# A change to a kernel

A Trainium2 kernel in Tile. Each change is traced through the code before it is run; then its result is given, and at the end why.

## The inputs

From the reference program:

~~~python
D_MODEL = 1024
BATCH = 1
SEQ = 256
DEPTH = 2
CHUNK = 64
Q_BLOCK = 128
EPS = 1e-6
NEG = -1e30
FOX_HEADS = 4
FOX_DIM = 64
DIFF_HEADS = 4
DIFF_QK = 64
DIFF_V = 2 * DIFF_QK
MLA_HEADS = 4
MLA_NOPE = 64
MLA_ROPE = 32
MLA_V = 64
MLA_Q_RANK = 256
MLA_KV_RANK = 128
ROPE_THETA = 10000.0
D_FF = 2816
CONV_W = 3
MIX_WIDTH = FOX_HEADS * FOX_DIM + DIFF_HEADS * DIFF_V + MLA_HEADS * MLA_V
IN_SIZES = (FOX_HEADS * FOX_DIM, FOX_HEADS * FOX_DIM, FOX_HEADS * FOX_DIM, FOX_HEADS,
            DIFF_HEADS * 2 * DIFF_QK, DIFF_HEADS * 2 * DIFF_QK, DIFF_HEADS * DIFF_V,
            MLA_Q_RANK, MLA_KV_RANK, MLA_ROPE)
IN_COLS = sum(IN_SIZES)
RET_HEAD_DIM = 128
RET_WIDTH = D_MODEL // 2
RET_HEADS = RET_WIDTH // RET_HEAD_DIM
HGRN_HEAD_DIM = 128
HGRN_WIDTH = D_MODEL - RET_WIDTH
HGRN_HEADS = HGRN_WIDTH // HGRN_HEAD_DIM
MIX_WIDTH_2 = RET_WIDTH + HGRN_WIDTH
IN_WIDTHS = [RET_WIDTH] * 4 + [HGRN_WIDTH] * 5
IN_COLS_2 = sum(IN_WIDTHS)
RET_CHUNK = 128
HGRN_CHUNK = 64
def setup_inputs(seed=0):
    out = dict(first_inputs(seed))
    for name, value in second_inputs(seed + 1).items():
        if name != "x":
            out[name + "_2"] = value
    return out
def setup_inputs(seed=0):
    import zlib
    import numpy as np
    out = dict(_drawn_inputs(seed))
    spreads = {}
    factors = {'q_norm_g': 8.0,
     'kv_norm_g': 6.026,
     'ret_norm_g_2': 3.542,
     'hgrn_norm_g_2': 3.692,
     'lower_bounds_2': 5.873,
     'norm2_g_2': 2.732,
     'final_norm_g_2': 2.824}
    for name, (base, spread) in spreads.items():
        noise = np.random.default_rng([zlib.crc32(name.encode()), seed]).standard_normal(out[name].shape)
        drawn = base * np.exp(spread * noise) if base else spread * noise
        out[name] = __import__('jax').numpy.asarray(drawn.astype(out[name].dtype))
    for name, factor in factors.items():
        out[name] = (out[name] * factor).astype(out[name].dtype)
    return out
~~~

## The kernel

This version passes the check below. Parts that the changes do not touch are left out, as marked.

~~~python
import math
from contextlib import ExitStack
import numpy as np
import concourse.bass as bass
import concourse.tile as tile
from concourse import mybir
from concourse._compat import with_exitstack
F32 = mybir.dt.float32
F32R = mybir.dt.float32r
U8 = mybir.dt.uint8
AF = mybir.ActivationFunctionType
OP = mybir.AluOpType
AX = mybir.AxisListType
PSUM = bass.MemoryType.PSUM
T = 256
D = 1024
KD = D // 128
DFF = 2816
# ... lines 19 to 24 stand in the diff
def host_constants():
    f = np.float32
    c = {}
    p = np.arange(128)
    t = np.arange(T)
    c["ident"] = np.eye(128, dtype=f)
# ... lines 31 to 56 left out
    c["iota32"] = np.broadcast_to(np.arange(32, dtype=f), (128, 32))
    return {k: np.ascontiguousarray(v) for k, v in c.items()}
def halves(n=2):
    return [(slice(i * 128, i * 128 + 128)) for i in range(n)]
def interleave(dense, chain):
# ... lines 62 to 68 stand in the diff
        active = [g for g in active if next(g, StopIteration) is not StopIteration]
# ... lines 70 to 76 stand in the diff
    def __init__(self, ctx, tc, a):
        self.ctx, self.tc, self.nc, self.a = ctx, tc, tc.nc, a
        self.C = self.pool(ctx, "consts")
        self.S = self.pool(ctx, "small", 8)
        self.pa = self.pool(ctx, "pacc", 4, space=PSUM)
        self.pm = self.pool(ctx, "pmm", 4, space=PSUM)
        self.n = 0
    def pool(self, ctx, name, bufs=1, **kw):
        return ctx.enter_context(self.tc.tile_pool(name=name, bufs=bufs, reuse_waits="tile", **kw))
    def nm(self, s):
        self.n += 1
        return f"{s}_{self.n}"
    def til(self, P, shape, tag, bufs=1, dt=F32):
        return P.tile(shape, dt, tag=tag, name=self.nm(tag), bufs=bufs)
    def acc(self):
        return self.pa.tile([128, 512], F32, tag="acc", name=self.nm("acc"))
    def mm(self):
        return self.pm.tile([128, 512], F32, tag="mm", name=self.nm("mm"))
    def small(self, n, tag="sm"):
        return self.S.tile([128, n], F32, tag=f"{tag}{n}", name=self.nm("sm"))
    def col(self, r):
        return self.pc[:, r:r + 1]
    def ring(self, ctx, name, size, **kw):
        self.RAW, self.ring_size, self.ring_next = self.pool(ctx, name, **kw), size, 0
    def raw(self, src, kc, n):
        t = self.RAW.tile([128, kc, n], F32, tag=f"raw{self.ring_next % self.ring_size}", name=self.nm("raw"))
# ... lines 103 to 111 stand in the diff
            h, l = (self.W.tile([128, u, n], F32R, tag=f"w{(self.w_next + j) % self.w_size}", name=self.nm("w" + "hl"[j]))
                    for j in range(2))
            self.w_next += 2
            r = raw[:, i * u:i * u + u]
            nc.scalar.copy(h, r)
            nc.vector.tensor_sub(l, r, h.bitcast(F32))
            parts.append((h, l))
        return lambda k: (parts[k // u][0][:, k % u], parts[k // u][1][:, k % u])
    def split_x(self, h, l, src, scale=None):
        nc = self.nc
        if scale is None:
            nc.scalar.copy(h, src)
            nc.vector.tensor_sub(l, src, h.bitcast(F32))
        else:
            nc.scalar.activation(h, src, AF.Copy, scale=scale)
            nc.vector.scalar_tensor_tensor(l, src, scale, h.bitcast(F32), OP.mult, OP.subtract)
    def mm_T(self, out, w, ft, x, kc=8):
        nc = self.nc
        for k in range(kc):
            wh, wl = w(k)
            xh, xl = x(k)
# ... lines 133 to 136 left out
    def mm_tok(self, out, x, m, w, c0, n, start, stop):
        nc = self.nc
        (wh, wl), (xh, xl) = w, x
        a, b = xh[:, m * 128:m * 128 + 128], xl[:, m * 128:m * 128 + 128]
        nc.tensor.matmul(out, lhsT=a, rhs=wh[:, c0:c0 + n], start=start, stop=False)
        nc.tensor.matmul(out, lhsT=a, rhs=wl[:, c0:c0 + n], start=False, stop=False)
        nc.tensor.matmul(out, lhsT=b, rhs=wh[:, c0:c0 + n], start=False, stop=stop)
    def item_T(self, w_in, c0, X, done):
        def run(w):
            ps = self.acc()
# ... lines 147 to 155 stand in the diff
                    acc.extend(self.acc() for m in range(2))
                for k in range(4):
                    for m in range(2):
# ... lines 159 to 213 stand in the diff
        self.x = C.tile([128, 2, D], F32, name="x_res")
        for m in range(2):
            nc.sync.dma_start(self.x[:, m], a["x"][0, m * 128:m * 128 + 128, :])
        self.ident = C.tile([128, 128], F32, name="ident")
        nc.sync.dma_start(self.ident, a["ident"])
# ... lines 219 to 233 left out
    def const(self, P, name, shape, dt=F32):
# ... lines 235 to 237 left out
    def setup_a(self, P):
# ... lines 239 to 243 left out
        self.tri = self.const(P, "tri", [128, 2, T])
        self.fmask = self.const(P, "fmask", [128, 384])
# ... lines 246 to 249 left out
        fb = a["fgate_b"]
        self.fb = P.tile([128, 2, 4], F32, name="fgate_b")
        q.dma_start(self.fb, bass.AP(tensor=fb.tensor, offset=fb.offset, ap=[[0, 128], [4, 2], [1, 4]]))
        pr = P.tile([128, 2, 2, 64], F32, name="lam_pr")
# ... lines 254 to 270 left out
        ps = self.mm()
        for l in range(2):
            crow = self.X.tile([44, 4, 128], F32, tag="xs", name=self.nm("crow"))
# ... lines 274 to 279 left out
    def softmax(self, A, ps, bias, tag):
# ... lines 281 to 285 left out
        for m, (c, n) in enumerate(((0, 128), (128, 256))):
            nc.vector.tensor_tensor_reduce(ns[:, c:c + n], ps[:, c:c + n], bias[:, c:c + n], -1.0, BIG,
                                           OP.add, OP.min, accum_out=mx[:, m:m + 1])
            nc.scalar.activation(p[:, c:c + n], ns[:, c:c + n], AF.Exp, bias=mx[:, m:m + 1], scale=-1.0,
                                 accum_out=rs[:, m:m + 1])
        return p, rs
    def transpose_p(self, A, p):
        nc = self.nc
        ps = self.mm()
        for b in range(3):
            nc.tensor.transpose(ps[:, b * 128:b * 128 + 128], p[:, b * 128:b * 128 + 128], self.ident)
        pt = self.til(A, [128, 384], "pt", 3)
        nc.scalar.copy(pt, ps[:, :384])
        return pt
# ... lines 300 to 306 stand in the diff
        def pair(k0):
            if k0 not in o_pairs:
                o_pairs[k0] = (self.til(self.X, [128, 2, T], "oh", 3, F32R), self.til(self.X, [128, 2, T], "ol", 3, F32R))
            return o_pairs[k0]
        wq = tile_([128, 2, 384], "wq")
        nc.sync.dma_start(wq, a["w_uq"][i].rearrange("(k p) c -> p k c", p=128))
        wkv = tile_([128, 4, 2, 64], "wkv")
        nc.sync.dma_start(wkv, a["w_ukv"][i].rearrange("p (h a d) -> p h a d", h=4, a=2))
        cq, ckv = tile_([128, 2, 256], "cq"), tile_([128, 2, 128], "ckv")
# ... lines 316 to 319 left out
        vm, qs = tile_([128, 2, 256], "vm"), tile_([128, 2, 4, 96], "qs")
        def latent_in(acc):
# ... lines 322 to 324 left out
            ss = self.small(4, "ss")
            for m in range(2):
                nc.scalar.activation(cq[:, m], acc[m][:, 0:256], AF.Square, scale=1.0 / 16, accum_out=ss[:, m:m + 1])
                nc.scalar.activation(ckv[:, m], acc[m][:, 256:384], AF.Square, scale=128.0 ** -0.5,
                                     accum_out=ss[:, 2 + m:3 + m])
            ms = self.small(4)
# ... lines 331 to 336 left out
        def latent():
# ... lines 338 to 350 left out
            for m in range(2):
# ... lines 352 to 355 left out
                pv = ps[:, :384].rearrange("p (h d) -> p h d", h=4)
# ... lines 357 to 377 left out
        dq, dk = tile_([128, 4, T], "dq"), tile_([128, 4, T], "dk")
        dv = tile_([128, 2, 512], "dv")
        def to_sb(dst, scale):
            return lambda ps: nc.scalar.activation(dst.rearrange("p a b -> p (a b)"), ps, AF.Copy, scale=scale)
        def dv_in(acc):
            for m in range(2):
# ... lines 384 to 397 stand in the diff
                        nc.scalar.activation(dst[b, 2 * ft + j], ps[b, ft * T:ft * T + T], AF.Copy, scale=scale)
# ... lines 399 to 405 stand in the diff
            nc.vector.tensor_scalar(z, z, 0.0, None, OP.min)
            nc.vector.tensor_sub(nlf, e, z)
            wc = self.til(self.X, [128, 2, 4, 128], "xs")
            nc.gpsimd.memset(wc, 0.0)
            for s in range(2):
                for pr in range(2):
                    for j in range(2):
                        base, b = 64 * (1 - j), s * 2 + pr
# ... lines 414 to 420 stand in the diff
                        nc.tensor.matmul(ps[:, :T], lhsT=wc[:, m, s * 2 + pr], rhs=self.tri[:, m], start=m == 0,
                                         stop=m == 1)
                    for j in range(2):
                        b = slice(64 * (1 - j), 64 * (1 - j) + 64)
                        nc.vector.tensor_copy(dst[b, 2 * pr + j], ps[b, :T])
        def attend(k0, pr, q, k, bias, v):
            hs = (2 * pr, 2 * pr + 1)
            sm = []
            for h in hs:
                ps = self.mm()
                nc.tensor.matmul(ps[:, 0:128], lhsT=q(h)[:, 0:128], rhs=k(h)[:, 0:128], start=True, stop=True)
                nc.tensor.matmul(ps[:, 128:384], lhsT=q(h)[:, 128:256], rhs=k(h), start=True, stop=True)
                sm.append(self.softmax(A, ps, bias, "0"))
            yield
            pts = []
            for p, rs in sm:
                ri = self.small(2)
                nc.vector.reciprocal(ri, rs)
                for m, (c, n) in enumerate(QT):
                    nc.vector.tensor_scalar(p[:, c:c + n], p[:, c:c + n], ri[:, m:m + 1], None, OP.mult)
                pts.append(self.transpose_p(A, p))
            yield
            po = self.mm()
            for kb in range(2):
                for j, h in enumerate(hs):
                    nc.tensor.matmul(po[64 * j:64 * j + 64, kb * 128:T], lhsT=v(kb, h),
                                     rhs=pts[j][:, 2 * kb * 128:2 * kb * 128 + T - kb * 128],
                                     start=kb == 0, stop=kb == 1, tile_position=(0, 64 * j))
            oh, ol = pair(k0)
            self.split_x(oh[:, pr], ol[:, pr], po[:, :T])
        def attend_diff(h):
# ... lines 452 to 475 left out
            ss = self.small(2, "ss")
            od = tile_([128, 2, 128], "od", 2)
            for m in range(2):
                nc.scalar.activation(od[:, m], po[:, m * 128:m * 128 + 128], AF.Square, scale=128.0 ** -0.5,
                                     accum_out=ss[:, m:m + 1])
            nc.vector.tensor_copy(od.rearrange("p a b -> p (a b)"), po[:, :T])
            ms = self.small(2)
# ... lines 483 to 485 left out
            for m in range(2):
                nc.vector.tensor_scalar(od[:, m], od[:, m], r[:, m:m + 1], None, OP.mult)
            ps = self.mm()
            for m in range(2):
                nc.tensor.transpose(ps[:, m * 128:m * 128 + 128], od[:, m], self.ident)
            oh, ol = pair(2 + h // 2 * 2)
# ... lines 492 to 510 stand in the diff
            return self.split_w(w[k0 * 128:k0 * 128 + 256, :].rearrange("(k p) c -> p k c", p=128), 2, D)
        def item(j):
            last = j == len(order) - 2
            ks = order[j:] if last else order[j:j + 1]
            def run(ws):
# ... lines 516 to 522 stand in the diff
        prods = [((h[:, k], l[:, k]), w(k)) for (h, l), w in blocks for k in range(2)]
        if not last:
            for j, (x, w) in enumerate(prods):
                for m in range(2):
                    for n in range(2):
                        self.mm_tok(acc[m][n], x, m, w, n * 512, 512, first and j == 0, False)
# ... lines 529 to 535 left out
    def rope_a_apply(self, A, dst, src, which, m, nh):
        nc = self.nc
        tab = self.rope_a[:, which, m]
        bc = lambda c0, n: tab[:, None, c0:c0 + n].to_broadcast([128, nh, n])
        t = self.til(A, [128, nh, 32], f"rope{nh}", 2)
        nc.vector.tensor_tensor(t[:, :, 0:16], src[:, :, 16:32], bc(32, 16), OP.mult)
        nc.vector.tensor_tensor(t[:, :, 16:32], src[:, :, 0:16], bc(48, 16), OP.mult)
        nc.vector.tensor_tensor(dst, src, bc(0, 32), OP.mult)
        nc.vector.tensor_add(dst, dst, t)
# ... lines 545 to 558 stand in the diff
                y.append(self.til(A, [128, 2, T], f"y{s}", 2))
                for j in range(2):
                    ft = s * 22 + b * 2 + j
                    cw = lambda r: self.cv[:, i, r, ft:ft + 1]
                    pj, yj = ps[s][:, j * T:j * T + T], y[s][:, j]
                    nc.scalar.activation(yj, pj, AF.Identity, bias=cw(3), scale=cw(2))
# ... lines 565 to 573 left out
        def weights(b):
            return self.split_w(w_down[b * 256:b * 256 + 256, :].rearrange("(k p) c -> p k c", p=128), 2, D)
        H = {}
        for b in range(NB):
            H[b] = up(b)
            if b >= LAG:
                self.tok_block(acc, [(H.pop(b - LAG), weights(b - LAG))], b == LAG, False)
        for b in range(NB - LAG, NB - 2):
            self.tok_block(acc, [(H.pop(b), weights(b))], False, False)
        self.tok_block(acc, [(H[b], weights(b)) for b in (NB - 2, NB - 1)], False, True)
    def final_norm(self, P, g):
        nc = self.nc
# ... lines 586 to 592 stand in the diff
    def setup_b(self, P):
        nc = self.nc
        self.rope_b = self.const(P, "rope_b", [128, 2, T])
        self.perm = self.const(P, "perm", [128, 128])
        self.decay = self.const(P, "decay", [128, 4, 384])
        self.iota32 = self.const(P, "iota32", [128, 32])
# ... lines 599 to 617 left out
        self.lb = P.tile([128, 4], F32, name="lb")
        nc.vector.tensor_add(self.lb, e[:, 0], e[:, 1])
        nc.vector.tensor_sub(self.lb, self.lb, e[:, 0])
        self.omlb = P.tile([128, 4], F32, name="omlb")
        nc.vector.tensor_scalar(self.omlb, self.lb, -1.0, 1.0, OP.mult, OP.add)
# ... lines 623 to 629 stand in the diff
        o_pairs = {}
        def pair(k0):
            if k0 not in o_pairs:
# ... lines 633 to 639 stand in the diff
        def f_in(d, half):
# ... lines 641 to 651 stand in the diff
            return done
        def q_in(half):
            hs = slice(2 * half, 2 * half + 2)
            def done(ps):
                sg = tile_([128, 512], "sg", 2)
# ... lines 657 to 664 stand in the diff
            return bass.AP(tensor=zz.tensor, offset=zz.offset,
                           ap=[list(zz.ap[0]), [step + 4 * T, 2], [2 * step, n // (2 * step)], [1, step]])
        def recurrence():
            for m in range(2):
                ps = self.mm()
# ... lines 670 to 673 left out
            for j in range(7):
# ... lines 675 to 678 left out
                for m in range(2):
                    ps = self.mm()
                    for h in range(4):
                        nc.tensor.matmul(iv(ps[:, h * 128:h * 128 + 128]), lhsT=KC[:, h, TS[m]],
                                         rhs=zview(ZQ, h * T + m * 128, 128, h_), start=True, stop=True)
                    nc.vector.copy_predicated(AT[:, m, :, TS[m]],
# ... lines 685 to 701 stand in the diff
                for h in range(4):
                    nc.tensor.matmul(ps[:, h * 128:h * 128 + 128], lhsT=ZK[:, m, h, TS[m]],
                                     rhs=ZQ[:, 1 - m, h, TS[1 - m]], start=True, stop=True)
                nc.scalar.copy(AT[:, m, :, TS[1 - m]], ps.rearrange("p (h t) -> p h t", h=4))
        def recurrence_out():
            o.append(self.til(self.X, [128, 2, 512], "xs"))
            for m in range(2):
# ... lines 709 to 713 left out
                ss = self.small(1, "ss")
                nc.scalar.activation(o[0][:, m], ph, AF.Square, scale=512.0 ** -0.5, accum_out=ss)
                ms = self.small(1)
# ... lines 717 to 720 left out
        def recurrence_gate():
            for m in range(2):
                nc.vector.tensor_mul(o[0][:, m], o[0][:, m], val["hg"][:, m])
            yield
            for pr in range(2):
                ps = self.mm()
                oh, ol = pair(4 + 2 * pr)
                for j in range(2):
                    for m in range(2):
# ... lines 730 to 739 stand in the diff
                nc.tensor.matmul(sw, lhsT=self.perm, rhs=raw, start=True, stop=True)
                bc = lambda r: self.rope_b[:, None, r].to_broadcast([128, 2, T])
                tmp = tile_([128, 2, T], "tmp", 2)
                nc.vector.tensor_tensor(tmp, sw.rearrange("p (h t) -> p h t", h=2), bc(1), OP.mult)
                nc.vector.tensor_tensor(dst, raw.rearrange("p (h t) -> p h t", h=2), bc(0), OP.mult)
                nc.vector.tensor_add(dst, dst, tmp)
            return done
        def copy_in(name, tag):
            def done(acc):
                dst = val[name] = tile_([128, 2, 512], tag)
                for m in range(2):
                    nc.scalar.copy(dst[:, m], acc[m])
            return done
        def silu_in(name, tag):
            def done(acc):
                dst = val[name] = tile_([128, 2, 512], tag)
                for m in range(2):
                    nc.scalar.activation(dst[:, m], acc[m], AF.Sigmoid)
                    nc.vector.tensor_mul(dst[:, m], dst[:, m], acc[m])
            return done
# ... lines 760 to 766 stand in the diff
                                        self.decay[:, h, 128 - 128 * s:384 - 128 * s], OP.mult)
            yield
            po = self.mm()
            for m in range(2):
                for s in range(2):
                    nc.tensor.matmul(po[:, m * 128:m * 128 + 128], lhsT=ra[:, s, TS[m]],
                                     rhs=val["rv"][:, s, h * 128:h * 128 + 128], start=s == 0, stop=s == 1)
            ss = self.small(2, "ss")
            od = tile_([128, 2, 128], "od", 2)
            for m in range(2):
                nc.scalar.activation(od[:, m], po[:, m * 128:m * 128 + 128], AF.Square, scale=128.0 ** -0.5,
                                     accum_out=ss[:, m:m + 1])
            ms = self.small(2)
            nc.vector.tensor_scalar(ms, ss, EPS, None, OP.add)
            r = self.rpow(ms, 2)
            for m in range(2):
                nc.vector.scalar_tensor_tensor(od[:, m], po[:, m * 128:m * 128 + 128], r[:, m:m + 1],
                                               val["rg"][:, m, h * 128:h * 128 + 128], OP.mult, OP.mult)
            yield
            ps = self.mm()
            for m in range(2):
# ... lines 788 to 822 stand in the diff
        lT = A.tile([16, T], F32, tag="wk", name=self.nm("lT"))
        nc.vector.tensor_copy(lT, lp[0:16, :T])
        lp = self.mm()
        for m in range(2):
            nc.tensor.transpose(lp[:, m * 16:m * 16 + 16], lT[:, TS[m]], self.ident[:16, :16])
        lv = lp[:, :32].rearrange("p (m e) -> p m e", m=2)
        nmx = self.small(2, "mx")
        nc.vector.tensor_reduce(nmx, lv, AX.X, OP.max, negate=True)
# ... lines 831 to 837 left out
        ps = self.mm()
# ... lines 839 to 849 left out
        ps = self.mm()
# ... lines 851 to 893 left out
        for g in range(4):
            G = [self.acc() for n in range(2)]
            U = [self.acc() for n in range(2)]
            for k in range(KD):
                rows = slice(k * 128, k * 128 + 128)
                xl = lambda e: xe[:, k, (4 * g + e) * 32:(4 * g + e) * 32 + 32]
# ... lines 900 to 916 left out
            for n in range(2):
                nc.scalar.copy(ye[:, n * 512:n * 512 + 512], Y[n])
            for m in range(2):
                for n in range(2):
                    ps = self.mm()
                    nc.tensor.matmul(ps, lhsT=gt[:, g, TS[m]], rhs=ye[:, n * 512:n * 512 + 512], start=True, stop=True)
# ... lines 923 to 928 stand in the diff
        nc = self.nc
        self.setup()
        with ExitStack() as sw:
            self.weight_pools(sw, "a")
            with ExitStack() as s:
                CA = self.pool(s, "consts_a")
                for i in range(2):
                    with ExitStack() as s2:
                        A = self.pool(s2, f"mix_a{i}")
                        self.X = self.pool(s2, f"mix_ax{i}")
                        self.mixer_a(i, A, CA)
                    with ExitStack() as s2:
                        A = self.pool(s2, f"ff_a{i}")
                        self.X = self.pool(s2, f"ff_ax{i}")
                        self.ff_a(i, A)
# ... lines 944 to 951 stand in the diff
            self.weight_pools(sw, "b")
            self.run_mixer_b(1)
        self.run_experts(1)
        with ExitStack() as s2:
            self.final_norm(self.pool(s2, "norm_b"), self.a["final_norm_g_2"])
# ... lines 957 to 993 left out
~~~

## The check

Each version is built for the chip and then run in the instruction-level simulator with its race detector on. The run must end, and the outputs must be finite and agree with the reference within bounds. A version can fail by a data race, a semaphore race, a deadlock, NaN or inf, wrong values, a read of memory that it has not written, or a refusal by the build. The simulator fills memory that was never written with NaN and refuses most reads of bytes that still belong to an earlier tile. Tile gives a tile its slot at its first write; tiles of one tag take their slots in the order in which the code first writes them, while other ready work may be reordered; a deadlock over slots is found when the kernel is built. The race detector takes semaphore waits and drains, with what follows from them, as order. Queue order serves between TensorE's matmuls and transposes, except in the row-tile case below; on another engine it does not order a compute instruction's write after an earlier compute instruction's read, whatever the distance. It also counts as data races, when nothing orders them, two engines on one PSUM bank and 32-partition quadrant, reads included; two matmuls from different row tiles of one tiling mode into one bank and quadrant; and two Pool instructions in which different Q7 cores both read or both write the same 16 partitions, the cores being counted from each operand's start partition. A wait on an engine's compute instruction covers its earlier compute instructions. Most reads of SBUF or PSUM bytes last written under another tensor's name are refused, padding included.

## Change 1, to the kernel above

~~~diff
--- before.py
+++ after.py
@@ -19,6 +19,7 @@
 NEG = -1e30
 EPS = 1e-6
 BIG = 3.0e38
+FENCE = (1, 4)
 R_LN1, R_LN2, R_DIFF, R_QN, R_KVN = 0, 16, 32, 34, 38
 R_N1, R_N2, R_RET, R_HGRN, R_LB = 40, 56, 72, 80, 88
 N_ROWS = 96
@@ -62,7 +63,7 @@
     active, step, ready = [], 0, None
     chain = list(chain)
     if dense:
-        ready = dense[0][0]()
+        ready = dense[0][0](0)
     while step < len(dense) or active or chain:
         active = [g() for n, g in chain if n == step] + active
         chain = [(n, g) for n, g in chain if n > step]
@@ -70,7 +71,7 @@
         if step < len(dense):
             now = ready
             if step + 1 < len(dense):
-                ready = dense[step + 1][0]()
+                ready = dense[step + 1][0](step + 1)
             dense[step][1](now)
         step += 1
 class Net:
@@ -103,9 +104,16 @@
         self.ring_next += 1
         self.nc.sync.dma_start(t, src)
         return t
-    def split_w(self, src, kc, n):
+    def split_w(self, src, kc, n, step=0):
         nc = self.nc
         raw = self.raw(src, kc, n)
+        with ExitStack() as st:
+            if FENCE[0] <= step < FENCE[1]:
+                for ins in self.fence:
+                    st.enter_context(self.tc.issue_after(ins))
+            return self.split_parts(raw, kc, n)
+    def split_parts(self, raw, kc, n):
+        nc = self.nc
         u = kc // 2
         parts = []
         for i in range(2):
@@ -147,9 +155,13 @@
             for ft in range(2):
                 self.mm_T(ps[:, ft * T:ft * T + T], w, ft, X)
             done(ps)
-        return [(lambda: self.split_w(w_in[:, c0:c0 + 256].rearrange("(k p) c -> p k c", p=128), 8, 256), run)]
-    def items_tok(self, w_in, c0, n, X, done):
+        return [(lambda step: self.split_w(w_in[:, c0:c0 + 256].rearrange("(k p) c -> p k c", p=128), 8, 256, step),
+                 run)]
+    def items_tok(self, w_in, c0, n, X, done, whole=False):
         acc = []
+        def weights(kk, step):
+            return self.split_w(w_in[kk * 512:kk * 512 + 512, c0:c0 + n].rearrange("(k p) c -> p k c", p=128), 4, n,
+                                step)
         def item(kk):
             def run(w):
                 if kk == 0:
@@ -159,55 +171,69 @@
                         self.mm_tok(acc[m][:, :n], X(kk * 4 + k), m, w(k), 0, n, kk + k == 0, kk * 4 + k == 7)
                 if kk == 1:
                     done(acc)
-            return (lambda: self.split_w(w_in[kk * 512:kk * 512 + 512, c0:c0 + n]
-                                         .rearrange("(k p) c -> p k c", p=128), 4, n), run)
-        return [item(0), item(1)]
-    def proj_T(self, w_in, c0, X):
-        out = []
-        interleave(self.item_T(w_in, c0, X, out.append), [])
-        return out[0]
-    def proj_tok(self, w_in, c0, n, X):
-        out = []
-        interleave(self.items_tok(w_in, c0, n, X, out.append), [])
-        return out[0]
+            return (lambda step: weights(kk, step), run)
+        def run_whole(ws):
+            acc.extend(self.acc() for m in range(2))
+            for m in range(2):
+                for k in range(8):
+                    self.mm_tok(acc[m][:, :n], X(k), m, ws[k // 4](k % 4), 0, n, k == 0, k == 7)
+            done(acc)
+        return [(lambda step: [weights(kk, step) for kk in range(2)], run_whole)] if whole else [item(0), item(1)]
     def rpow(self, ms, k):
         r = self.small(k)
         self.nc.gpsimd.tensor_tensor(r, ms, self.mhalf[:, :k], OP.pow)
         return r
-    def token_rstd(self, m, junk):
+    def token_ms(self, src, junk):
         nc = self.nc
         ss = self.small(2, "ss")
         for n in range(2):
-            c = slice(n * 512, n * 512 + 512)
-            nc.scalar.activation(junk[:, c], self.x[:, m, c], AF.Square, scale=D ** -0.5, accum_out=ss[:, n:n + 1])
+            nc.scalar.activation(junk(n), src[:, n * 512:n * 512 + 512], AF.Square, scale=D ** -0.5,
+                                 accum_out=ss[:, n:n + 1])
         ms = self.small(1)
-        nc.vector.scalar_tensor_tensor(ms, ss[:, 0:1], EPS, ss[:, 1:2], OP.add, OP.add)
+        nc.vector.tensor_scalar(ms, ss[:, 0:1], ss[:, 1:2], None, OP.add)
+        return ms
+    def token_rstd(self, src, junk):
+        ms = self.token_ms(src, junk)
+        self.nc.vector.tensor_scalar(ms, ms, EPS, None, OP.add)
         return self.rpow(ms, 1)
-    def token_norm(self, P):
-        nc = self.nc
+    def gain(self, g):
+        t = self.G.tile([128, D], F32, tag="g", name=self.nm("gain"), bufs=2)
+        self.nc.gpsimd.dma_start(t, bass.AP(tensor=g.tensor, offset=g.offset, ap=[[0, 128], [1, D]]))
+        return t
+    def norm_T(self, P, g, before=None):
+        nc = self.nc
+        N = [slice(n * 512, n * 512 + 512) for n in range(2)]
+        gb = self.gain(before) if before is not None else None
+        g = self.gain(g)
         xs = self.til(P, [128, 2, D], "xs")
-        for m in range(2):
-            r = self.token_rstd(m, xs[:, m])
-            for n in range(2):
-                c = slice(n * 512, n * 512 + 512)
-                nc.vector.tensor_scalar(xs[:, m, c], self.x[:, m, c], r, None, OP.mult)
-        return xs
-    def transposed(self, xs):
-        for kk in range(KD // 2):
-            ps = self.mm()
-            for m in range(2):
-                for j in range(2):
-                    k = kk * 2 + j
-                    self.nc.tensor.transpose(ps[:, j * T + m * 128:j * T + m * 128 + 128],
-                                             xs[:, m, k * 128:k * 128 + 128], self.ident)
-            for j in range(2):
-                yield kk * 2 + j, ps[:, j * T:j * T + T]
-    def norm_T(self, P, row):
-        xs = self.token_norm(P)
         xh = self.til(P, [128, KD, T], "xh", dt=F32R)
         xl = self.til(P, [128, KD, T], "xl", dt=F32R)
-        for k, ps in self.transposed(xs):
-            self.split_x(xh[:, k], xl[:, k], ps, self.col(row + k))
+        for m in range(2):
+            x = self.x[:, m]
+            if gb is None:
+                r = self.token_rstd(x, lambda n: xs[:, m, N[n]])
+                for c in N:
+                    nc.vector.scalar_tensor_tensor(xs[:, m, c], x[:, c], r, g[:, c], OP.mult, OP.mult)
+            else:
+                r1 = self.token_rstd(x, lambda n: self.mm())
+                for c in N:
+                    nc.vector.tensor_mul(xs[:, m, c], x[:, c], gb[:, c])
+                ms = self.token_ms(xs[:, m], lambda n: self.mm())
+                nc.vector.tensor_scalar(ms, ms, r1, r1, OP.mult, OP.mult)
+                nc.vector.tensor_scalar(ms, ms, EPS, None, OP.add)
+                r = self.rpow(ms, 1)
+                nc.vector.tensor_mul(r, r, r1)
+                for c in N:
+                    nc.scalar.activation(x[:, c], xs[:, m, c], AF.Copy, scale=r1)
+                    nc.vector.scalar_tensor_tensor(xs[:, m, c], xs[:, m, c], r, g[:, c], OP.mult, OP.mult)
+            for kk in range(2):
+                ps = self.mm()
+                for j in range(4):
+                    k = kk * 4 + j
+                    nc.tensor.transpose(ps[:, j * 128:j * 128 + 128], xs[:, m, k * 128:k * 128 + 128], self.ident)
+                h, l = (z[:, kk * 4:kk * 4 + 4, m * 128:m * 128 + 128] for z in (xh, xl))
+                pv = ps.rearrange("p (j t) -> p j t", j=4)
+                self.fence = [nc.scalar.copy(h, pv).ins, nc.vector.tensor_sub(l, pv, h.bitcast(F32)).ins]
         return lambda k: (xh[:, k], xl[:, k])
     def setup(self):
         nc, a, C = self.nc, self.a, self.C
@@ -300,7 +326,7 @@
     def mixer_a(self, i, A, CA):
         nc, a = self.nc, self.a
         w_in = a["w_in"][i]
-        X = self.norm_T(self.X, R_LN1 + i * 8)
+        X = self.norm_T(self.X, a["ln1_g"][i])
         tile_ = lambda shape, tag, bufs=1, dt=F32: self.til(A, shape, tag, bufs, dt)
         QT = ((0, 128), (128, 256))
         o_pairs = {}
@@ -384,14 +410,15 @@
                 nc.scalar.copy(dv[:, m], acc[m])
             if i == 0:
                 self.setup_conv(CA, A)
-        fv = tile_([128, 2, 260], "fv")
-        fq, fk = tile_([128, 4, T], "fq"), tile_([128, 4, T], "fk")
+        fin = {}
         nlf = tile_([128, 2, 4], "nlf")
         def fv_in(acc):
-            for m in range(2):
-                nc.vector.tensor_copy(fv[:, m], acc[m][:, :260])
-        def fqk_in(dst, scale):
+            fin["v"] = tile_([128, 2, 260], "cq")
+            for m in range(2):
+                nc.vector.tensor_copy(fin["v"][:, m], acc[m][:, :260])
+        def fqk_in(name, tag, scale):
             def done(ps):
+                dst = fin[name] = tile_([128, 4, T], tag)
                 for ft in range(2):
                     for j in range(2):
                         b = slice(64 * j, 64 * j + 64)
@@ -399,7 +426,7 @@
             return done
         def gates():
             z, e = tile_([128, 2, 4], "z"), tile_([128, 2, 4], "e")
-            nc.vector.tensor_tensor(z, fv[:, :, 256:260], self.fb[:, None, i, :].to_broadcast([128, 2, 4]), OP.add)
+            nc.vector.tensor_tensor(z, fin["v"][:, :, 256:260], self.fb[:, None, i, :].to_broadcast([128, 2, 4]), OP.add)
             nc.scalar.activation(e, z, AF.Abs)
             nc.scalar.activation(e, e, AF.Exp, scale=-1.0)
             nc.scalar.activation(e, e, AF.Ln, bias=1.0)
@@ -414,7 +441,7 @@
                         nc.gpsimd.tensor_copy(wc[:, :, b, base + s], nlf[:, :, 2 * pr + j])
                         nc.gpsimd.memset(wc[0:1, 0, b, base + 1 - s:base + 2 - s], -1.0 if s == 0 else 1.0)
             yield
-            for s, dst in ((0, fk), (1, fq)):
+            for s, dst in ((0, fin["k"]), (1, fin["q"])):
                 for pr in range(2):
                     ps = self.mm()
                     for m in range(2):
@@ -492,19 +519,19 @@
             self.split_x(oh[:, h % 2], ol[:, h % 2], ps[:, :T], self.dg[:, i:i + 1])
         mla = lambda pr: attend(6, pr, lambda h: qT[:, h], lambda h: kT[:, h], self.cmask,
                                 lambda m, h: vm[:, m, h * 64:h * 64 + 64])
-        fox = lambda pr: attend(0, pr, lambda h: fq[:, h], lambda h: fk[:, h], self.fmask,
-                                lambda m, h: fv[:, m, h * 64:h * 64 + 64])
-        dense = self.items_tok(w_in, 2308, 416, X, latent_in) + self.items_tok(w_in, 1796, 512, X, dv_in)
+        fox = lambda pr: attend(0, pr, lambda h: fin["q"][:, h], lambda h: fin["k"][:, h], self.fmask,
+                                lambda m, h: fin["v"][:, m, h * 64:h * 64 + 64])
+        dense = self.items_tok(w_in, 2308, 416, X, latent_in, True) + self.items_tok(w_in, 1796, 512, X, dv_in)
         for half in range(2):
             hs = slice(2 * half, 2 * half + 2)
             dense += self.item_T(w_in, 772 + 256 * half, X, to_sb(dq[:, hs], 0.125))
             dense += self.item_T(w_in, 1284 + 256 * half, X, to_sb(dk[:, hs], 1.0))
         dense += self.items_tok(w_in, 512, 260, X, fv_in)
-        dense += self.item_T(w_in, 0, X, fqk_in(fq, 0.125)) + self.item_T(w_in, 256, X, fqk_in(fk, 1.0))
+        dense += self.item_T(w_in, 0, X, fqk_in("q", "qs", 0.125)) + self.item_T(w_in, 256, X, fqk_in("k", "wq", 1.0))
         dense += self.items_out(a["w_o"][i], pair, (6, 2, 4, 0))
-        interleave(dense, [(2, latent)] + [(6 + pr, lambda pr=pr: mla(pr)) for pr in range(2)] +
-                   [(7 + h, lambda h=h: attend_diff(h)) for h in range(4)] + [(10, gates)] +
-                   [(12, lambda pr=pr: fox(pr)) for pr in range(2)])
+        interleave(dense, [(1, latent)] + [(5 + pr, lambda pr=pr: mla(pr)) for pr in range(2)] +
+                   [(6 + h, lambda h=h: attend_diff(h)) for h in range(4)] + [(10, gates)] +
+                   [(11, lambda pr=pr: fox(pr)) for pr in range(2)])
     def items_out(self, w, pair, order):
         acc = []
         def weights(k0):
@@ -516,7 +543,7 @@
                 if j == 0:
                     acc.extend([self.acc() for n in range(2)] for m in range(2))
                 self.tok_block(acc, [(pair(k0), w_) for k0, w_ in zip(ks, ws)], j == 0, last)
-            return (lambda: [weights(k0) for k0 in ks], run)
+            return (lambda step: [weights(k0) for k0 in ks], run)
         return [item(j) for j in range(len(order) - 1)]
     def tok_block(self, acc, blocks, first, last):
         nc = self.nc
@@ -545,14 +572,14 @@
     def ff_a(self, i, A):
         nc, a = self.nc, self.a
         w_up, w_down = a["w_up"][i], a["w_down"][i]
-        X = self.norm_T(self.X, R_LN2 + i * 8)
+        X = self.norm_T(self.X, a["ln2_g"][i])
         acc = [[self.acc() for n in range(2)] for m in range(2)]
         NB, LAG = DFF // 256, 3
         def up(b):
             ps, y = [], []
             for s in range(2):
                 w = self.split_w(w_up[:, s * DFF + b * 256:s * DFF + b * 256 + 256]
-                                 .rearrange("(k p) c -> p k c", p=128), 8, 256)
+                                 .rearrange("(k p) c -> p k c", p=128), 8, 256, b)
                 ps.append(self.mm())
                 for j in range(2):
                     self.mm_T(ps[s][:, j * T:j * T + T], w, j, X)
@@ -586,7 +613,7 @@
         t = self.til(P, [128, 2, D], "xs")
         nc.gpsimd.dma_start(t[:, 0], bass.AP(tensor=g.tensor, offset=g.offset, ap=[[0, 128], [1, D]]))
         for m in range(2):
-            r = self.token_rstd(m, t[:, 1])
+            r = self.token_rstd(self.x[:, m], lambda n: t[:, 1, n * 512:n * 512 + 512])
             for n in range(2):
                 c = slice(n * 512, n * 512 + 512)
                 nc.vector.scalar_tensor_tensor(self.x[:, m, c], self.x[:, m, c], r, t[:, 0, c], OP.mult, OP.mult)
@@ -623,7 +650,7 @@
     def mixer_b(self, i, A):
         nc, a = self.nc, self.a
         w_in = a["w_in_2"][i]
-        X = self.norm_T(self.X, R_N1 + i * 8)
+        X = self.norm_T(self.X, a["norm1_g_2"][i], a["final_g"] if i == 0 else None)
         tile_ = lambda shape, tag, bufs=1, dt=F32: self.til(A, shape, tag, bufs, dt)
         cs = 128.0 ** -0.5
         TS = halves()
@@ -633,7 +660,7 @@
                 o_pairs[k0] = (self.til(self.X, [128, 2, T], "oh", 3, F32R), self.til(self.X, [128, 2, T], "ol", 3, F32R))
             return o_pairs[k0]
         ZQ, ZK = tile_([128, 2, 4, T], "ZQ"), tile_([128, 2, 4, T], "ZK")
-        F = [tile_([128, 2, 4, T >> j], f"F{j % 2}") for j in range(7)]
+        F = [[tile_([128, 4, T], f"F0{d}") for d in range(2)]]
         q2, ks = tile_([128, 4, T], "q2"), tile_([128, 4, T], "ks")
         AT = tile_([128, 2, 4, T], "AT")
         o = []
@@ -641,11 +668,11 @@
             hs = slice(2 * half, 2 * half + 2)
             def done(ps):
                 pv = ps.rearrange("p (h t) -> p h t", h=2)
-                nc.scalar.activation(F[0][:, d, hs], pv, AF.Sigmoid)
+                nc.scalar.activation(F[0][d][:, hs], pv, AF.Sigmoid)
                 nc.scalar.activation(ZK[:, 1 - d, hs], pv, AF.Sigmoid, scale=-1.0)
                 if i > 0:
                     for h in (2 * half, 2 * half + 1):
-                        nc.vector.tensor_scalar(F[0][:, d, h], F[0][:, d, h], self.omlb[:, h:h + 1],
+                        nc.vector.tensor_scalar(F[0][d][:, h], F[0][d][:, h], self.omlb[:, h:h + 1],
                                                 self.lb[:, h:h + 1], OP.mult, OP.add)
                         nc.vector.tensor_scalar(ZK[:, 1 - d, h], ZK[:, 1 - d, h], self.omlb[:, h:h + 1], None,
                                                 OP.mult)
@@ -657,8 +684,8 @@
                 nc.scalar.activation(sg, ps, AF.Sigmoid)
                 nc.gpsimd.tensor_tensor(ks[:, hs], ZK[:, 0, hs], ZK[:, 1, hs], OP.add)
                 nc.vector.scalar_tensor_tensor(q2[:, hs].rearrange("p a b -> p (a b)"), ps, cs, sg, OP.mult, OP.mult)
-                nc.vector.tensor_tensor(ZQ[:, :, hs], F[0][:, :, hs], q2[:, None, hs].to_broadcast([128, 2, 2, T]),
-                                        OP.mult)
+                for d in range(2):
+                    nc.vector.tensor_tensor(ZQ[:, d, hs], F[0][d][:, hs], q2[:, hs], OP.mult)
             return done
         def zview(z, off, n, step):
             zz = z.rearrange("p d h t -> p (d h t)")[:, off:off + 1]
@@ -685,17 +712,26 @@
                                               self.level[:, None, j, :].to_broadcast([128, 4, 128]),
                                               ps.rearrange("p (h t) -> p h t", h=4))
                 nh = 4 * T // (2 * h_)
-                Fv = F[j].rearrange("p d h (n two) -> p d (h n) two", two=2)
+                Fv = [f.rearrange("p h (n two) -> p (h n) two", two=2) for f in F[j]]
                 Qv = ZQ.rearrange("p d h t -> p d (h t)").rearrange("p d (n two r) -> p d n two r", two=2, r=h_)
                 Kv = ZK.rearrange("p d h t -> p d (h t)").rearrange("p d (n two r) -> p d n two r", two=2, r=h_)
-                for eng, dst, f in ((nc.gpsimd, Kv[:, 0, :, 0, :], Fv[:, 1, :, 1:2]),
-                                    (nc.vector, Kv[:, 1, :, 1, :], Fv[:, 0, :, 0:1]),
-                                    (nc.vector, Qv[:, 0, :, 0, :], Fv[:, 0, :, 1:2]),
-                                    (nc.vector, Qv[:, 1, :, 1, :], Fv[:, 1, :, 0:1])):
+                for eng, dst, f in ((nc.gpsimd, Kv[:, 0, :, 0, :], Fv[1][:, :, 1:2]),
+                                    (nc.vector, Kv[:, 1, :, 1, :], Fv[0][:, :, 0:1]),
+                                    (nc.vector, Qv[:, 0, :, 0, :], Fv[0][:, :, 1:2]),
+                                    (nc.vector, Qv[:, 1, :, 1, :], Fv[1][:, :, 0:1])):
                     eng.tensor_tensor(dst, dst, f.to_broadcast([128, nh, h_]), OP.mult)
                 if j < 6:
-                    nc.vector.tensor_tensor(F[j + 1].rearrange("p d h n -> p d (h n)"), Fv[:, :, :, 0],
-                                            Fv[:, :, :, 1], OP.mult)
+                    f = tile_([128, 2, 4, T >> j + 1], f"F{2 - (j + 1) % 2}")
+                    F.append([f[:, d] for d in range(2)])
+                    if j == 0:
+                        for d in range(2):
+                            nc.vector.tensor_tensor(f[:, d].rearrange("p h n -> p (h n)"), Fv[d][:, :, 0],
+                                                    Fv[d][:, :, 1], OP.mult)
+                    else:
+                        fv = fw.rearrange("p d h (n two) -> p d (h n) two", two=2)
+                        nc.vector.tensor_tensor(f.rearrange("p d h n -> p d (h n)"), fv[:, :, :, 0], fv[:, :, :, 1],
+                                                OP.mult)
+                    fw = f
                 yield
             for m in range(2):
                 ps = self.mm()
@@ -730,10 +766,12 @@
                         nc.tensor.transpose(ps[:, j * T + m * 128:j * T + m * 128 + 128],
                                             o[0][:, m, (2 * pr + j) * 128:(2 * pr + j) * 128 + 128], self.ident)
                     self.split_x(oh[:, j], ol[:, j], ps[:, j * T:j * T + T], self.col(R_HGRN + 4 * i + 2 * pr + j))
-        rq, rk = tile_([128, 4, T], "rq"), tile_([128, 4, T], "rk")
         val = {}
-        def rope_in(dst):
+        def rope_in(name, half):
             def done(ps):
+                if half == 0:
+                    val[name] = self.til(self.X, [128, 4, T], "xs") if name == "rq" else tile_([128, 4, T], "F01")
+                dst = val[name][:, 2 * half:2 * half + 2]
                 raw = tile_([128, 512], "sg", 2)
                 nc.scalar.copy(raw, ps)
                 sw = self.mm()
@@ -760,7 +798,7 @@
         def retention(h):
             ps = self.mm()
             for s in range(2):
-                nc.tensor.matmul(ps[:, s * T:s * T + T], lhsT=rk[:, h, TS[s]], rhs=rq[:, h], start=True, stop=True)
+                nc.tensor.matmul(ps[:, s * T:s * T + T], lhsT=val["rk"][:, h, TS[s]], rhs=val["rq"][:, h], start=True, stop=True)
             ra = tile_([128, 2, T], "tmp", 2)
             for s in range(2):
                 nc.vector.tensor_tensor(ra[:, s], ps[:, s * T:s * T + T],
@@ -788,35 +826,43 @@
                 nc.tensor.transpose(ps[:, TS[m]], od[:, m], self.ident)
             oh, ol = pair(h // 2 * 2)
             self.split_x(oh[:, h % 2], ol[:, h % 2], ps[:, :T], self.col(R_RET + 4 * i + h))
-        dense = []
+        dense = self.items_tok(w_in, 1024, 512, X, copy_in("rv", "rv"), True)
         for d, c0 in ((1, 2560), (0, 3072)):
             for half in range(2):
                 dense += self.item_T(w_in, c0 + 256 * half, X, f_in(d, half))
         for half in range(2):
             dense += self.item_T(w_in, 2048 + 256 * half, X, q_in(half))
-        for c0, dst in ((0, rq), (512, rk)):
+        for c0, name in ((0, "rq"), (512, "rk")):
             for half in range(2):
-                dense += self.item_T(w_in, c0 + 256 * half, X, rope_in(dst[:, 2 * half:2 * half + 2]))
-        dense += self.items_tok(w_in, 1024, 512, X, copy_in("rv", "rv"))
-        dense += self.items_tok(w_in, 1536, 512, X, silu_in("rg", "rg"))
+                dense += self.item_T(w_in, c0 + 256 * half, X, rope_in(name, half))
+        dense += self.items_tok(w_in, 1536, 512, X, silu_in("rg", "F00"))
         dense += self.items_tok(w_in, 3584, 512, X, copy_in("hv", "ks"))
         dense += self.items_tok(w_in, 4096, 512, X, silu_in("hg", "q2"))
         dense += self.items_out(a["w_out_2"][i], pair, (0, 2, 4, 6))
-        interleave(dense, [(6, recurrence)] + [(14 + h, lambda h=h: retention(h)) for h in range(4)] +
-                   [(17, recurrence_out), (18, recurrence_gate)])
+        interleave(dense, [(7, recurrence)] + [(12 + h, lambda h=h: retention(h)) for h in range(4)] +
+                   [(16, recurrence_out), (17, recurrence_gate)])
     def experts(self, i, A):
         nc, a = self.nc, self.a
         tile_ = lambda shape, tag, bufs=1, dt=F32: self.til(A, shape, tag, bufs, dt)
         gc = lambda k: self.col(R_N2 + i * 8 + k)
         TS = halves()
         wr = self.wr[:, i]
-        xs = self.token_norm(self.X)
+        xs = self.til(self.X, [128, 2, D], "xs")
+        for m in range(2):
+            r = self.token_rstd(self.x[:, m], lambda n: xs[:, m, n * 512:n * 512 + 512])
+            for n in range(2):
+                c = slice(n * 512, n * 512 + 512)
+                nc.vector.tensor_scalar(xs[:, m, c], self.x[:, m, c], r, None, OP.mult)
         xT = self.til(self.X, [128, KD, T], "xe")
-        for k, ps in self.transposed(xs):
-            if k % 2:
-                nc.scalar.activation(xT[:, k], ps, AF.Copy, scale=gc(k))
-            else:
-                nc.vector.tensor_scalar(xT[:, k], ps, gc(k), None, OP.mult)
+        for kk in range(KD // 2):
+            ps = self.mm()
+            for m in range(2):
+                for j in range(2):
+                    k = kk * 2 + j
+                    nc.tensor.transpose(ps[:, j * T + m * 128:j * T + m * 128 + 128], xs[:, m, k * 128:k * 128 + 128],
+                                        self.ident)
+            nc.scalar.activation(xT[:, 2 * kk], ps[:, :T], AF.Copy, scale=gc(2 * kk))
+            nc.vector.tensor_scalar(xT[:, 2 * kk + 1], ps[:, T:], gc(2 * kk + 1), None, OP.mult)
         lp = self.mm()
         for k in range(KD):
             nc.tensor.matmul(lp[0:16, :T], lhsT=wr[:, k], rhs=xT[:, k], start=k == 0, stop=k == KD - 1)
@@ -923,6 +969,7 @@
                     xv = self.x[:, m, n * 512:n * 512 + 512]
                     nc.vector.tensor_add(xv, xv, ps)
     def weight_pools(self, ctx, name):
+        self.G = self.pool(ctx, f"gains_{name}", side="right")
         self.ring(ctx, f"raw_{name}", 3, side="right")
         self.W, self.w_size, self.w_next = self.pool(ctx, f"split_{name}", side="right"), 12, 0
     def run(self, out):
@@ -944,8 +991,6 @@
             s = self.ctx
             CB = self.pool(s, "consts_b")
             self.setup_b(CB)
-            with ExitStack() as s2:
-                self.final_norm(self.pool(s2, "norm_a"), self.a["final_g"])
             self.run_mixer_b(0)
         self.run_experts(0)
         with ExitStack() as sw:
~~~

### Trace

1. The hunks, in order.
 - `FENCE = (1, 4)` is added, and `interleave` passes the step number to each weight loader.
 - `split_w` takes `step`, puts its splits behind `self.fence` for steps 1 to 3, and calls `split_parts`.
 - `item_T`/`items_tok` pass `step`. `whole=True` makes one item of eight k-slices with two accumulators. `proj_T`/`proj_tok` go.
 - `token_ms`, `token_rstd`, `gain` (tag `g`, 2 buffers of 4096 B) and `norm_T` are new or rewritten. The gain now multiplies in token layout, and PSUM `mm` tiles serve as junk.
 - `mixer_a`: `fv`, `fq`, `fk` move to tags `cq`, `qs`, `wq`. The chain starts move to 1, 5, 6, 10, 11.
 - `items_out`, `ff_a` and `final_norm` adapt to the new signatures.
 - `mixer_b`: `final_g` is folded into `norm_T`. `F` is split into `F00`, `F01`, `F1`, `F2`; `rq` goes in `xs`, `rk` in `F01`, `rg` in `F00`. The dense order and starts change.
 - `experts` inlines the norm and transposes. `weight_pools` gains pool `G`. The separate `final_norm` call goes.

2. Fence. Does `self.fence` exist before its first use? `X = self.norm_T(...)` runs before `interleave` and before `up(b)`, and its last trip sets the scalar copy and the vector sub. The edges run from those earlier instructions to later ones on the same engine, so they point forward. `dense[0][0](0)` gets step 0 and no edge. No cycle arises from these lines.

3. `run_whole`, first item of `mixer_a`: `ws[k // 4](k % 4)` with k = 0..7 gives ws[0] slices 0..3, then ws[1] slices 0..3. `split_parts` with kc=4 makes u=2, two parts of h and l, so four `w` tags per half and eight of 12 for the pair. The next item's prefetch takes four more, 12 in total, and raw tags rotate over 3. Start is at k=0 and stop at k=7, per accumulator m, each in its own bank. Nothing collides.

4. `norm_T`. `tensor_scalar(ms, ss[:, 0:1], ss[:, 1:2], None, OP.add)` has an fp32 [P,1] pointer scalar, which is legal. `tensor_scalar(ms, ms, r1, r1, ...)` has two pointer scalars of one dtype. `vector.tensor_sub(l, pv, h.bitcast(F32))` has one PSUM input, and the Trainium skill (PSUM page) allows at most one. The transposes fill `ps` at j*128 for j=0..3, 512 columns, exactly one bank. The junk `mm` tiles take fp32 ScalarE writes of 512 columns and nobody reads them.

5. Folded norm arithmetic: xs = x·gb, r1 = rstd(x), ms = mean(xs²)·r1² + EPS, r = ms^-0.5·r1. The stored x is xs·r1, and the normed value is xs·r·g. This equals two norms in sequence. `tensor_mul(xs, x, gb)` reads x before `activation(x[:, c], ...)` overwrites it.

6. `mixer_a` dense steps, counted: latent 0; dv 1, 2; dq/dk for half 0 at 3, 4 and for half 1 at 5, 6; fv 7, 8; fq 9; fk 10; output items 11, 12, 13. `latent` at 1 follows the copy done at step 0. `mla` at 5 keeps the old distance of four steps. `attend_diff(h)` at 6+h: h=0 needs dk of step 4, and h=2 at step 8 needs dk of step 6. Those hold.

7. Gates. Its first segment at step 10 reads `fin["v"]`, made at dense step 8. `gates` has one `yield`, and every line of it is printed or in the diff. Its second segment therefore runs at step 11. It needs `fin["k"]`, made by dense step 10, so the name exists.

8. Fox now starts at 11 (before: 12). Which runs first at step 11? `active = [g() for n, g in chain if n == step] + active` puts new generators in front, and the next `active` line advances each once from the left. At step 11 the list begins with fox(0) and fox(1); gates comes later. Under the old numbers gates wrote at 11 and fox read at 12.

9. What does fox read? `attend` starts with `matmul(ps[:, 0:128], lhsT=q(h)[:, 0:128], rhs=k(h)[:, 0:128])`, where q(h) is `fin["q"][:, h]`: all 128 partitions. Who wrote them?
 - `fqk_in`: j=0 gives b = 0..63 for heads 0 and 2; j=1 gives b = 64..127 for heads 1 and 3.
 - The other half, `b = slice(64 * (1 - j), 64 * (1 - j) + 64)`, comes only from `nc.vector.tensor_copy(dst[b, 2 * pr + j], ps[b, :T])` in the second segment of gates.
 
 For head 0, partitions 64..127 of both `fin["q"]` and `fin["k"]` have no writer before the read.

10. Could another write or a scheduler move save it? `fin["q"]` and `fin["k"]` are fresh tiles from `tile_([128, 4, T], tag)`, with no memset. The matmul is traced before the gate copy, so dependency tracking makes the copy wait for the read, not the reverse. Every schedule reads first.

11. What do the bytes hold? `fin["q"]` sits in the slot of `qs`, [128,2,4,96] = 768 elements; `fin["k"]` sits in that of `wq`, [128,2,384] = 768. Each new tile has 1024 elements, so head 0 (elements 0..255) overlays bytes last written under the old names where `qs` and `wq` filled them. `wq` is filled by a DMA over all 128 partitions, so the `rhs` read at partitions 64..127 meets another tile's data. Elements 768..1023 (head 3) were not covered by either tile. The simulator refuses either kind of read.

12. Slot reuse otherwise: `cq` is rewritten at step 8, after `latent`, which must be done before `mla` at 5. The tag takes the larger size (260 against 256 columns). That closes.

13. `mixer_b` steps: rv 0; f 1..4; q 5, 6; rq 7, 8; rk 9, 10; rg 11, 12; hv 13, 14; hg 15, 16; out 17..19.
 - `recurrence` at 7 reads `F[0]` at its j=0 trip, in step 7, or 8 if the left-out lines hold a yield. `rk` takes `F01` at 9 and `rg` takes `F00` at 12, both later.
 - F tags: j=0 writes F1 (128 wide), j=1 F2 (64), j=2 F1 (32), j=5 F2 (4). `fw` is the previous level, and the last trip, j=6, makes none.
 - `retention(3)` reads `rq` at step 15, and `o` takes `xs` at 16.
 - `retention(0)` reads `rg` at 13, after 12. `recurrence_gate` at 17 reads `hg` of 16. Pair 6 at step 18 reuses pair 0's slot after its matmuls of step 17.
 
 No fault is found there.

14. Space: the new pool adds 8192 B per partition on the right, while tiles in `mixer_a` and `mixer_b` shrink. Left-out tiles prevent a total.

15. Weighing. The only fault found is certain on every schedule and lies in the first layer, `mixer_a(0)`: fox's first score matmul reads the gate halves of `fin["q"]` and `fin["k"]` before gates writes them. The forecast is a refused read of bytes that still belong to an earlier tile or were never written. A build refusal for space is the lesser possibility.

Verdict before the run: it reads memory that it has not written, or goes out of bounds (chance of passing: 4 in 100).

### Result

The version read memory that it had not written, or went out of bounds.

~~~text
RuntimeError: Attempt to read data for sbuf tensor qs_223_1100 (id: 196) accessed memory that's potentially conflicting with
  - qs_26_176 (line 91, id: 31)
~~~

## Trying a fix

Steps 8 to 11 found it: qs_223_1100 is `fin["q"]`, qs_26_176 the old `qs`. Fox cannot start at 12: its third segment would miss output step 13. The gate copies must precede it within step 11, as an entry listed before fox.

~~~diff
--- before.py
+++ after.py
@@ -433,5 +433,5 @@
             nc.vector.tensor_scalar(z, z, 0.0, None, OP.min)
             nc.vector.tensor_sub(nlf, e, z)
-            wc = self.til(self.X, [128, 2, 4, 128], "xs")
+            wc = fin["w"] = self.til(self.X, [128, 2, 4, 128], "xs")
             nc.gpsimd.memset(wc, 0.0)
             for s in range(2):
@@ -442,4 +442,6 @@
                         nc.gpsimd.memset(wc[0:1, 0, b, base + 1 - s:base + 2 - s], -1.0 if s == 0 else 1.0)
             yield
+        def gate_rows():
+            wc = fin.pop("w")
             for s, dst in ((0, fin["k"]), (1, fin["q"])):
                 for pr in range(2):
@@ -451,4 +453,5 @@
                         b = slice(64 * (1 - j), 64 * (1 - j) + 64)
                         nc.vector.tensor_copy(dst[b, 2 * pr + j], ps[b, :T])
+            yield
         def attend(k0, pr, q, k, bias, v):
             hs = (2 * pr, 2 * pr + 1)
@@ -531,5 +534,5 @@
         dense += self.items_out(a["w_o"][i], pair, (6, 2, 4, 0))
         interleave(dense, [(1, latent)] + [(5 + pr, lambda pr=pr: mla(pr)) for pr in range(2)] +
-                   [(6 + h, lambda h=h: attend_diff(h)) for h in range(4)] + [(10, gates)] +
+                   [(6 + h, lambda h=h: attend_diff(h)) for h in range(4)] + [(10, gates), (11, gate_rows)] +
                    [(11, lambda pr=pr: fox(pr)) for pr in range(2)])
     def items_out(self, w, pair, order):
~~~

At step 11 `gate_rows` is advanced before fox(0) and fox(1), after `fin["k"]` was made at dense step 10, so both 64-partition halves of every head are written before the score matmuls. Fox still ends at step 13, before the last output item reads `pair(0)`. No tile is added; only the order of the four `mm` tiles moves. The main risk is a later fault that the stopped run hid, in `mixer_b` or in left-out lines. Chance of passing: 77 in 100.

The patched version passed the check.

The run confirms that gate copies listed before `fox` at step 11 cure the fault, and that nothing hidden fails the check; the patched version was not run on a chip. The starts at 10 and 11 stay. "must precede it within step 11, as an entry listed before fox" is too narrow: with `fin["k"]` made at dense step 10, the copies could also head fox's own generator.

## Why change 1 failed

The deciding rule is the check's refusal of bytes that still belong to an earlier tile; which segment comes first follows from `interleave`, which puts new generators in front. Before the change `fox` started at 12, after the second segment of `gates` at 11. A chip would be harmed: the traced order makes the copy wait for the read, so the scores would use stale data (not run).

The trace in hindsight. Steps 8 and 9 decided it, and they hold: new generators go in front, and partitions 64 to 127 of head 0 have only the later gate copy as writer. Step 11 predicted the overlap with the old `qs`, which the message confirms; its parallel claim for `wq` is not named there. What filled the old `qs` stands in left-out lines. Step 13 left open a yield in left-out lines; the pass of the patched version shows no fault there. Step 14 formed no total; the failing run had already got past the build, which settles its space doubt.

To carry over. When start steps of interleaved generators move, check for each reader that every part of the operand that it reads, each partition range included, is written by code that runs before it, in the same segment, another segment, a dense item or before `interleave`. Count each `yield` and the order of generators within a step. A tile that reuses another tile's tag may hold that tile's bytes wherever it has not been written.
